# A change to a kernel

A Trainium2 kernel in raw Bass. Each change is traced through the code before it is run; then its result is given, and at the end why.

## The inputs

From the reference program:

~~~python
D_MODEL = 1024
BATCH = 1
SEQ = 1024
DEPTH = 2
N_META = 16
HEAD_DIM = 64
RWKV_HEADS = 8
RWKV_WIDTH = RWKV_HEADS * HEAD_DIM
DECAY_LORA = 64
ICLR_LORA = 64
GATE_LORA = 160
GN_EPS = 64e-5
MLA_HEADS = 8
QK_NOPE_DIM = 64
QK_ROPE_DIM = 32
V_HEAD_DIM = 64
Q_LORA_RANK = 256
KV_LORA_RANK = 256
ROPE_THETA = 10000.0
ATTN_BLOCK = 128
MLA_WIDTH = MLA_HEADS * V_HEAD_DIM
D_FF = 2816
CONV_WIDTH = 3
N_BRANCHES = 2
RWKV_COLS = 3 * RWKV_WIDTH + DECAY_LORA + ICLR_LORA + GATE_LORA
MLA_COLS = Q_LORA_RANK + KV_LORA_RANK + QK_ROPE_DIM
GATE_COLS = N_BRANCHES * D_MODEL
IN_COLS = RWKV_COLS + MLA_COLS + GATE_COLS
DEEPNORM_ALPHA = float((2 * DEPTH) ** 0.25)
DEEPNORM_BETA = float((8 * DEPTH) ** -0.25)
LN_EPS = 1e-5
RMS_EPS = 1e-6
kernel_name = "hybrid_rwkv7_mla_convffn_deepnorm"
~~~

The reference program's inputs, by name, type and shape:

~~~text
x: float32 [1, 1024, 1024]
meta_tokens: float32 [16, 1024]
ln_in_g: float32 [1024]
ln_in_b: float32 [1024]
w_in: float32 [2, 1024, 4416]
mu_shift: float32 [2, 1824]
w0: float32 [2, 512]
w_lora_up: float32 [2, 64, 512]
a0: float32 [2, 512]
a_lora_up: float32 [2, 64, 512]
g_lora_up: float32 [2, 160, 512]
k_k: float32 [2, 512]
k_a: float32 [2, 512]
r_k: float32 [2, 8, 64]
lnx_g: float32 [2, 512]
lnx_b: float32 [2, 512]
q_norm_g: float32 [2, 256]
w_uq: float32 [2, 256, 768]
kv_norm_g: float32 [2, 256]
w_uk: float32 [2, 256, 512]
w_uv: float32 [2, 256, 512]
w_proj_rwkv: float32 [2, 512, 1024]
w_proj_mla: float32 [2, 512, 1024]
w_out: float32 [2, 1024, 1024]
ln1_g: float32 [2, 1024]
ln1_b: float32 [2, 1024]
w_up: float32 [2, 1024, 5632]
conv_w: float32 [2, 3, 5632]
conv_b: float32 [2, 5632]
w_down: float32 [2, 2816, 1024]
ln2_g: float32 [2, 1024]
ln2_b: float32 [2, 1024]
~~~

## The kernel

This version passes the check below. Parts that the changes do not touch are left out, as marked.

~~~python
import itertools
import math
from contextlib import ExitStack
import concourse.bass as bass
from concourse import mybir
F32 = mybir.dt.float32
F32R = mybir.dt.float32r
ACT = mybir.ActivationFunctionType
ALU = mybir.AluOpType
AX = mybir.AxisListType
P = 128
DM = 1024
SEQ = 1024
META = 16
T = SEQ + META
DEPTH = 2
KD = DM // P
# ... lines 18 to 47 left out
TD = T // 2
TQ = TD // 2
KF = FT // 2
MF = KD // 2
ORDER = (1, 3, 5, 6, 7, 4, 2)
RING = 14
NU = len(ORDER) * MF
# ... lines 55 to 70 left out
    def __init__(self, sem, credit=0, step=1):
        self.sem, self.credit, self.step = sem, credit, step
    def of(self, n):
        return n * self.step + self.credit * self.step
    def give(self, eng):
        eng.sem_inc(self.sem, self.credit * self.step)
class Steps:
    def __init__(self, sem, names):
        self.sem, self.names, self.per, self.at = sem, list(names), len(names), 0
        assert len(set(self.names)) == self.per, self.names
    def give(self, eng):
        eng.sem_inc(self.sem, self.per)
    def did(self, ins, name):
        assert self.names[self.at] == name, (self.names[self.at], name)
        self.at = (self.at + 1) % self.per
        ins.then_inc(self.sem, 1)
    def of(self, i, name, back=0):
        value = i * self.per + (1 - back) * self.per + self.names.index(name) + 1
        assert not isinstance(value, int) or value > 0, (i, name, back)
        return value
class Phase:
    FIRST = 180
# ... lines 93 to 95 left out
    def __enter__(self):
        self.stack = ExitStack()
        self.sems = [self.stack.enter_context(self.nc.semaphore(n, num=self.FIRST + i)) for i, n in enumerate(self.names)]
        self.block_cm = self.nc.Block()
        self.block = self.block_cm.__enter__()
        return self.block, self.sems
    def __exit__(self, *e):
        self.block_cm.__exit__(*e)
        nums = sorted(s.num for s in self.sems)
# ... lines 105 to 107 left out
def build(nc, a, out):
# ... lines 109 to 117 left out
    def after(name, shape, dt=F32):
# ... lines 119 to 154 left out
    wsum_d = dram("wsum_scratch", [4, MF, P, KF, P])
# ... lines 156 to 190 left out
    def keep_warm(bank, n):
        for _ in range(n):
            nc.tensor.matmul(psum[0:CH, bank, 0:4 * CH], ident[0:CH, 0:CH], pair_mask[:, :], start=True, stop=True)
# ... lines 194 to 273 left out
    with Phase(nc, "const_loaded", "inv_loaded", "act_steps", "dve_steps", "pool_steps", "pe_tr", "pe_rows", "rows_loaded", "first0_in", "first1_in", "ident_in", "first_up", "diag_zero", "diag_in",
# ... lines 275 to 279 left out
        acts, dves, pools = Steps(act_s, act_names), Steps(dve_s, dve_names), Steps(pool_s, pool_names)
# ... lines 281 to 481 left out
    def landing(name, l, n):
        return landings.enter_context(nc.semaphore(f"{name}{l}", num=Phase.FIRST - 1 - Phase.LATE * l - n))
# ... lines 484 to 486 left out
    def layer(l):
# ... lines 488 to 556 left out
        dve_names = ["gd1pad", "n0", "n1", "ra", "rb", "rr", "n2", "n3"]
# ... lines 558 to 634 left out
        for n in range(-1, NS):
# ... lines 636 to 638 left out
            sums = sums_at(n) if n >= 0 else []
# ... lines 640 to 646 left out
            pe_n += row_names[2] + [f"M{x}_{G}" for x, G in shifts] + [f"RS{x}_{G}" for x, G in sums]
            pe_n += [f"O{m}" for m in outputs_at(n)] if n < 0 or not outputs_inside(n) else []
            act_n += [f"mc{x}_{G}_{e}" for x, G in shifts for e in range(2)]
            act_n += [f"rc{x}_{G}" for x, G in sums]
# ... lines 651 to 669 left out
        with Phase(nc, "raw0_loaded", "raw1_loaded", "hi_done", "split", "used", "act_steps", "dve_steps", "pe_tile",
# ... lines 671 to 674 left out
                   "t_pe_steps", "t_act_steps", "t_dve_steps", "t_pool_steps", "qk00_in", "qk01_in", "qk10_in", "qk11_in", "v0_in", "v1_in", "y0_out", "next_in", "next_hi", "next_lo", "pads", "next_tile") as (block, sm):
            hi_done, split, used = sm[2:5]
            l_acts, l_dves = Steps(sm[5], act_names), Steps(sm[6], dve_names)
            pe_tile, mla_w, kr_out, tables = sm[7:11]
            u_acts = Steps(sm[11], [f"cp{n}" for n in copied] + [f"v{c}" for c in range(NKB) if v_by_act(c)])
            u_dves = Steps(sm[12], [f"{x}{i}" for i in range(2) for x in ("ra", "rb", "rr")] + [f"v{c}" for c in range(NKB) if not v_by_act(c)])
# ... lines 681 to 684 left out
            pes, acts, dves, pools = Steps(sm[32], pe_n), Steps(sm[33], act_n), Steps(sm[34], dve_n), Steps(sm[35], pool_n)
            qk_in, v_in, y_out = (sm[36:38], sm[38:40]), sm[40:42], (sm[42], y_landed[l])
            next_in, next_hi, next_lo, pads, next_tile = sm[43:48]
# ... lines 688 to 810 left out
            def _(pool):
# ... lines 812 to 843 left out
                def add(n):
# ... lines 845 to 858 left out
                    elif c == 1 and G:
# ... lines 860 to 866 left out
                for n in range(NS):
# ... lines 868 to 870 left out
                    if quarter_at(n):
# ... lines 872 to 876 left out
                        nc.gpsimd.tensor_tensor(w_lo[u][:, cols], w_raw[u][:, cols], w_hi[u][:, cols], ALU.subtract).then_inc(next_lo, 1)
# ... lines 878 to 882 left out
            def _(pe):
# ... lines 884 to 890 left out
                if l == 0:
                    keep_warm(7, 2)
# ... lines 893 to 896 left out
                keep_warm(7, 2)
# ... lines 898 to 905 left out
                for n, (kind, i) in enumerate(tiles):
# ... lines 907 to 910 left out
                    elif n == 1:
                        pe.wait_ge(l_acts.sem, l_acts.of(0, "ln_k"))
                    elif kind == "kn" and i == 0:
# ... lines 914 to 1046 left out
                pe.wait_ge(next_lo, 8)
# ... lines 1048 to 1053 left out
            def _(act):
                l_acts.give(act)
                def latent_tile(n, u, t, slot):
                    act.wait_ge(used, u + 1)
                    if l and u < 2:
                        for dst, kind, name in ((latent[:, n, :], ACT.Copy, "cp"), (sq[slot][:, :], ACT.Square, "sq")):
                            for c in range(2):
                                at, q = c * TD, (TD // 2, (TP - TD) // 2)[c]
# ... lines 1062 to 1088 left out
                for m, n in enumerate(copied):
# ... lines 1090 to 1095 left out
                    elif m >= 2:
# ... lines 1097 to 1233 left out
        wsum = [place(f"wsum{i}", [P, 4, MF * P], F32, 229344 - (2 - i) * 16 * MF * P) for i in range(2)]
# ... lines 1235 to 1248 left out
        assert max(mix_end, gate_end) <= 229344 - 2 * 16 * MF * P
# ... lines 1250 to 1301 left out
        with Phase(nc, "raw0_loaded", "raw1_loaded", "hi_done", "split", "used", "act_pre", "dve_pre",
# ... lines 1303 to 1308 left out
            apre, dpre = Steps(sm[5], pre_act), Steps(sm[6], pre_dve)
            racts, rdves = Steps(sm[7], ["raw0", "raw1"]), Steps(sm[8], ["mu0", "d0", "m0", "mu1", "d1", "m1"])
# ... lines 1311 to 1314 left out
            sums = Steps(sm[15], [f"{n}{k}" for k in range(KF) for n in ("s1_", "s3_", "s2_", "s4_")])
            w_dn = a["w_down"][l]
            raw_in = [Count(s, 0, 16) for s in sm[16:18]]
            pes, acts, dves = Steps(sm[18], pe_n), Steps(sm[19], act_n), Steps(sm[20], dve_n)
# ... lines 1319 to 1328 left out
            def _(sp):
                def wsum_load(k):
# ... lines 1331 to 1333 left out
                    for q, (kb, mb) in enumerate(((0, 1), (0, 0), (1, 1), (1, 0))):
                        sp.dma_start(wsum[b][:, q, :], w_dn[(kb * KF + k) * P:(kb * KF + k + 1) * P, mb * MF * P:(mb + 1) * MF * P]).then_inc(wsum_in[b], 16)
                def wsum_store(k):
                    sp.wait_ge(sums.sem, sums.of(0, f"s4_{k}"))
# ... lines 1338 to 1341 left out
                for u in range(nt):
# ... lines 1343 to 1345 left out
                    elif u >= 2:
# ... lines 1347 to 1418 left out
            def _(pool):
                def weight_sums(k):
# ... lines 1421 to 1423 left out
                    sums.did(nc.gpsimd.tensor_tensor(a22, a21, a22, ALU.add), f"s1_{k}")
                    pool.wait_ge(sums.sem, sums.of(0, f"s1_{k}"))
                    sums.did(nc.gpsimd.tensor_tensor(a21, a11, a21, ALU.subtract), f"s3_{k}")
                    pool.wait_ge(sums.sem, sums.of(0, f"s3_{k}"))
                    sums.did(nc.gpsimd.tensor_tensor(a11, a22, a11, ALU.subtract), f"s2_{k}")
                    pool.wait_ge(sums.sem, sums.of(0, f"s2_{k}"))
                    sums.did(nc.gpsimd.tensor_tensor(a12, a12, a11, ALU.subtract), f"s4_{k}")
                used.give(pool)
                sums.give(pool)
# ... lines 1433 to 1439 left out
            def _(pe):
# ... lines 1441 to 1508 left out
                keep_warm(7, 2)
# ... lines 1510 to 1762 left out
        with Phase(nc, "pe_steps", "act_steps", "dve_steps", "chunk0_in", "chunk1_in", "chunk2_in", "inv0_in", "inv1_in", "zeros", "centre_done", "gate_high", "gate_low", "gate_moved") as (block, sm):
            centre_done, gate_high, gate_low, gate_moved = sm[9:13]
            pes, acts, dves = Steps(sm[0], pe_n), Steps(sm[1], act_n), Steps(sm[2], dve_n)
# ... lines 1766 to 1797 left out
            def _(pe):
# ... lines 1799 to 1816 left out
                def pairs(c, j):
# ... lines 1818 to 1820 left out
                    for e in range(2):
                        if j:
                            pe.wait_ge(dves.sem, dves.of(0, f"am{c}_{2 * (j - 1) + e}"))
                        elif c:
# ... lines 1825 to 1903 left out
                for k in range(-2, NC):
                    s, n, f = at_stage(k)
                    if k == -1:
                        keep_warm(7, 2)
# ... lines 1908 to 2082 left out
        db = after("db", [P, MF])
# ... lines 2084 to 2086 left out
        WP = MF * P
# ... lines 2088 to 2100 left out
        TB = 4 * MF * TD
        t_at = {1: (base + TB, base), 2: (base + 2 * TB + 64 + TB, base + 2 * TB + 64), 3: (TOP, TOP + TB), 4: (TOP + 3 * TB, TOP + 2 * TB)}
        assert t_at[2][0] + TB <= mid_at and t_at[4][0] + 2 * ROW <= 229344 and t_at[1][0] + 2 * ROW <= t_at[2][1]
        t_hi = {n: place(f"t{n}_hi", [P, MF, TD], F32R, at[0]) for n, at in t_at.items()}
        t_lo = {n: place(f"t{n}_lo", [P, MF, TD], F32R, at[1]) for n, at in t_at.items()}
        t_raw = {n: place(f"t{n}_raw", [P, MF, TD], F32, at[1]) for n, at in t_at.items()}
# ... lines 2107 to 2118 left out
        PAIR = 4 * TD
        dw_bytes = 4 * KF * P
        def pieces(name, n, at):
            his = place(f"{name}_hi", [P, n, TD], F32R, at)
            los = place(f"{name}_lo", [P, n, TD], F32R, at + n * PAIR)
            raws = place(f"{name}_raw", [P, n, TD], F32, at + n * PAIR)
# ... lines 2125 to 2132 left out
        xq = place("xq", [P, KF, TD], F32, 16512)
        zq = place("zq", [P, KF, TD], F32, 16512 + KF * PAIR)
        ring_c, raws_c = pieces("ring_c", 5, 16512 + 2 * KF * PAIR)
        assert 16512 + 2 * KF * PAIR + 10 * PAIR <= w_at
        yq = place("yq", [P, KF, TD], F32, TOP)
# ... lines 2138 to 2162 left out
        class ShiftedNorm:
            def __init__(self, sems, more, g_col, b_col, mean_bank, var_bank):
                self.pe = Steps(sems[0], ["C0", "C1", "C2", "mean", "sums", "var"])
                self.act = Steps(sems[1], [f"cc{b}" for b in range(NB)] + [f"sq{k}" for k in range(KD)] + ["dd", "ln", "rs"] + [f"hi{k}" for k in range(KD)] + more)
# ... lines 2167 to 2174 left out
                self.dve = Steps(sems[2], dve)
                self.g_col, self.b_col = g_col, b_col
                self.mean_bank, self.var_bank = mean_bank, var_bank
        def shift_pe(pe, n, b):
            n.pe.did(nc.tensor.matmul(psum[:, 6 + b % 2, 0:NW], ones[:, :], tot[:, nrange(b)], start=True, stop=True), f"C{b}")
        def shifted_pe(pe, n):
# ... lines 2181 to 2183 left out
            n.pe.did(last, "mean")
# ... lines 2185 to 2187 left out
            n.pe.did(last, "sums")
# ... lines 2189 to 2191 left out
            n.pe.did(last, "var")
            keep_warm(7, 10)
        def shifted_act(act, n):
            for b in range(NB):
                act.wait_ge(n.pe.sem, n.pe.of(0, f"C{b}"))
                n.act.did(nc.scalar.activation(c_mean[:, nrange(b)], psum[:, 6 + b % 2, 0:NW], ACT.Copy, scale=1.0 / (SHIFT * P)), f"cc{b}")
            for k in range(KD):
# ... lines 2199 to 2201 left out
                elif k == KD - 1:
# ... lines 2203 to 2226 left out
            n.dve.did(nc.vector.tensor_tensor(sq_sum[:, :], sq_sum[:, :], sq_tmp[j % 2][:, :], ALU.add), f"q{j}")
        def shifted_dve(dve, n):
            stt = nc.vector.scalar_tensor_tensor
            def corrected(k):
                n.dve.did(nc.vector.tensor_tensor(acc[:, k, :], d_last[:, :] if k == KD - 1 else acc[:, k, :], delta[:, :], ALU.subtract), f"s{k}")
            def scaled(k):
                dve.wait_ge(n.dve.sem, n.dve.of(0, f"s{k}"))
                n.dve.did(stt(acc[:, k, :], acc[:, k, :], vecs[:, n.g_col + k:n.g_col + k + 1], lrs[:, :], ALU.mult, ALU.mult), f"n{k}")
            n.dve.did(nc.vector.tensor_tensor(d_last[:, :], acc[:, KD - 1, :], c_mean[:, :], ALU.subtract), f"d{KD - 1}")
            dve.wait_ge(n.pe.sem, n.pe.of(0, "mean"))
            n.dve.did(stt(chunks3(delta[:, :]), n.mean_bank, 1.0 / DM, chunks3(c_mean[:, :]), ALU.mult, ALU.subtract), "delta")
            dve.wait_ge(n.dve.sem, n.dve.of(0, "delta"))
            corrected(0)
            dve.wait_ge(n.act.sem, n.act.of(0, "dd"))
            dve.wait_ge(n.pe.sem, n.pe.of(0, "var"))
            n.dve.did(stt(chunks3(lrs[:, :]), n.var_bank, 1.0 / DM, chunks3(dd[:, :]), ALU.mult, ALU.subtract), "v")
            for k in range(1, 4):
                corrected(k)
            dve.wait_ge(n.act.sem, n.act.of(0, "rs"))
            scaled(0)
            for k in range(KD):
                if k + 1 < KD:
                    if k + 1 > 3:
                        corrected(k + 1)
                    scaled(k + 1)
                dve.wait_ge(n.act.sem, n.act.of(0, f"hi{k}"))
                n.dve.did(stt(h_lo[:, k, :], acc[:, k, :], vecs[:, n.b_col + k:n.b_col + k + 1], h_hi[:, k, :], ALU.add, ALU.subtract), f"lo{k}")
        COLS = (slice(0, TD), slice(TD, TP))
        QUARTER = (TD // 2, (TP - TD) // 2)
        half_row = [place(f"half{i}", [P, TP - TD if i < 4 else TD], F32, TOP + (4 * (TP - TD) + 31) // 32 * 32 * i) for i in range(9)]
        e_tot, e_sqs, e_sqt, r_tot, r_mean, r_last, r_delta, r_dd = half_row[0], half_row[1], half_row[2:4], half_row[4], half_row[5], half_row[6], half_row[7], half_row[8]
        sqs, sqt = e_sqs[:, 0:TD], [t[:, 0:TD] for t in e_sqt]
        def quarters(ap):
            return ap.rearrange("p (b n) -> p b n", b=2)
        def acc_half(k, c):
            return acc[:, k, COLS[c]]
        def bank2(b, c):
            return psum[:, b:b + 2, 0:QUARTER[c]]
        def ones_half(bank, c, src, start, stop):
            n = QUARTER[c]
            for q in range(2):
                last = nc.tensor.matmul(psum[:, bank + q, 0:n], ones[:, :], src[:, q * n:(q + 1) * n], start=start, stop=stop)
# ... lines 2269 to 2275 stand in the diff
                act += ["sq7", "dd", "ln", "rs"]
                if final:
                    act += [f"b{k}" for k in range(5)] + ["ev0_1", "b5", "ev0_3", "b6", "b7", "ev1_1", "ev1_3"]
                else:
                    act += [f"b{k}" for k in range(KD)]
                self.act = Steps(sems[1], act)
                dve = [f"e_t{k}" for k in range(1, KD)] + ["e_c0", "e_c1"]
                for k in range(2, KD):
                    dve += [f"e_c{k}", f"e_q{k - 1}"]
                dve += [f"e_q{KD - 1}", "e_n0", "e_n1", "t1", "t2", "t3"] + [f"e_n{k}" for k in range(2, 6)] + ["t4", "e_n6", "e_n7"]
                dve += [f"d{k}" for k in range(5)] + ["q1", "q2", "t5", "d5", "q3", "q4"]
                dve += (["e_ev0_4", "e_ev0_6"] if final else ["e_lo0", "e_lo1"]) + ["t6", "d6"]
                dve += (["e_ev1_4", "e_ev1_6"] if final else []) + ["d7", "delta"] + ([] if final else ["e_lo2"]) + ["s0", "v"]
                dve += ["s1", "s2", "s3", "s4"] if final else [f"e_lo{k}" for k in range(3, KD)]
                if final:
                    dve += [f"n{k}" for k in range(4)] + ["s5", "n4", "s6", "n5", "ev0_0", "s7", "n6", "ev0_2", "n7", "ev1_0", "ev1_2"]
                else:
                    dve += ["n0", "s1", "n1"]
                    for k in range(KD):
                        dve += [f"lo{k}"] + ([f"s{k + 2}", f"n{k + 2}"] if k + 2 < KD else [])
                self.dve = Steps(sems[2], dve)
                self.g_col, self.b_col, self.final = g_col, b_col, final
        def mean_of_first(n):
            for c in range(NB):
                nc.tensor.matmul(n.mean_bank[:, c, :], ones[:, :], tot[:, nrange(c)], start=True, stop=False)
        def late_pe(pe, n, turned, u):
            if u == 21:
                pe.wait_ge(n.dve.sem, n.dve.of(0, f"e_t{KD - 1}"))
                n.pe.did(ones_half(4, 1, e_tot, True, True), "e_mean")
            if u == 25:
                pe.wait_ge(n.dve.sem, n.dve.of(0, "t3"))
                n.pe.did(ones_half(4, 0, r_tot, True, True), "C")
            if u in (26, 27) and n.final:
                h = u - 26
                for i in range(4, 8):
                    if h == 0:
                        pe.wait_ge(n.act.sem, n.act.of(0, "cc"))
                    else:
                        pe.wait_ge(n.act.sem, n.act.of(0, f"e_b{KD - 1}"))
                        who = (n.dve, n.act)[i % 2]
                        pe.wait_ge(who.sem, who.of(0, f"e_ev0_{i}"))
                    for k in range(4):
                        last = turn(4 * h + k, i, i)
                    last.then_inc(turned, 1)
# ... lines 2320 to 2325 stand in the diff
            def evict(h):
                for i in (5, 7):
                    act.wait_ge(turned, 4 * h + i - 3)
                    if h == 0:
                        act.wait_ge(p_lo.sem, p_lo.of(0, f"4_{KF - 1}"))
                    n.act.did(nc.scalar.activation(ot[h][i][:, :], psum[:, i, :], ACT.Copy), f"e_ev{h}_{i}")
            def normal(k):
                act.wait_ge(n.dve.sem, n.dve.of(0, f"e_n{k}"))
                if not n.final and k == 0:
                    act.wait_ge(p_lo.sem, p_lo.of(0, f"2_{KF - 1}"))
                dst = acc_half(k, 1) if n.final else h_hi[:, k, COLS[1]]
                n.act.did(nc.scalar.activation(dst, acc_half(k, 1), ACT.Identity, bias=vecs[:, n.b_col + k:n.b_col + k + 1]), f"e_b{k}")
            if u == 21:
                for k in range(KD):
                    act.wait_ge(n.dve.sem, n.dve.of(0, f"e_c{k}"))
                    if k >= 3:
                        act.wait_ge(n.dve.sem, n.dve.of(0, f"e_q{k - 2}"))
                    n.act.did(nc.scalar.activation((e_sqt[k % 2] if k else e_sqs)[:, :], acc_half(k, 1), ACT.Square), f"e_sq{k}")
            if u == 22:
                act.wait_ge(n.pe.sem, n.pe.of(0, "e_var"))
                n.act.did(nc.scalar.activation(quarters(e_tot[:, :]), bank2(6, 1), ACT.Ln, bias=EPS_LN, scale=1.0 / DM), "e_ln")
                act.wait_ge(n.act.sem, n.act.of(0, "e_ln"))
                n.act.did(nc.scalar.activation(e_tot[:, :], e_tot[:, :], ACT.Exp, scale=-0.5), "e_rs")
            if u == 24:
                for k in range(4):
                    normal(k)
            if u == 25:
                act.wait_ge(n.pe.sem, n.pe.of(0, "C"))
                n.act.did(nc.scalar.activation(quarters(r_mean[:, :]), bank2(4, 0), ACT.Copy, scale=1.0 / (4 * P)), "cc")
                for k in range(4, KD):
                    normal(k)
                for k in range(3):
                    squared(act, n, k)
            if u == 26:
                for k in range(3, 5):
                    squared(act, n, k)
                if not n.final:
                    for s in range(2):
                        next_high(s)
                squared(act, n, 5)
                if n.final:
                    evict(0)
            if u == 27:
                squared(act, n, 6)
                if n.final:
                    evict(1)
        def squared(act, n, k):
# ... lines 2373 to 2375 left out
            elif k == KD - 1:
                act.wait_ge(n.dve.sem, n.dve.of(0, "q4"))
            n.act.did(nc.scalar.activation((sqs, sqt[1], sqt[0], sqt[1], sqt[0], sqt[1], e_tot[:, 0:TD], sqt[0])[k][:, :], r_last[:, :] if k == KD - 1 else acc_half(k, 0), ACT.Square), f"sq{k}")
        def late_dve(dve, n, turned, u):
# ... lines 2380 to 2382 left out
            def summed_square(name, sq, before):
# ... lines 2384 to 2386 left out
                total_, one = (e_sqs, e_sqt) if name[0] == "e" else (sqs, sqt)
                n.dve.did(tt(total_[:, :], total_[:, :], one[int(name[-1]) % 2][:, :], ALU.add), name)
            def total(k):
                if k > 1:
                    mine(f"t{k - 1}")
                if k > 3:
                    dve.wait_ge(ddn.sem, ddn.of(0, taken_name(2, k - 4)))
                if k == 4:
                    dve.wait_ge(n.pe.sem, n.pe.of(0, "C"))
                n.dve.did(tt(r_tot[:, :], acc_half(0, 0) if k == 1 else r_tot[:, :], acc_half(k, 0), ALU.add), f"t{k}")
            def scaled(k):
                dve.wait_ge(n.act.sem, n.act.of(0, "e_rs"))
                n.dve.did(stt(acc_half(k, 1), acc_half(k, 1), vecs[:, n.g_col + k:n.g_col + k + 1], e_tot[:, :], ALU.mult, ALU.mult), f"e_n{k}")
# ... lines 2400 to 2410 left out
            if u in (16, 20):
                dve.wait_ge(p_lo.sem, p_lo.of(0, f"7_{KF - 1}"))
                dve.wait_ge(ddn.sem, ddn.of(0, taken_name(6 if u == 16 else 7, MF - 1)))
                for k in range(1, 4) if u == 16 else range(4, KD):
                    if k > 1:
                        mine(f"e_t{k - 1}")
                    n.dve.did(tt(e_tot[:, :], acc_half(4, 1) if k == 1 else e_tot[:, :], acc_half((k + 4) % KD, 1), ALU.add), f"e_t{k}")
            if u == 21:
                dve.wait_ge(n.pe.sem, n.pe.of(0, "e_mean"))
# ... lines 2420 to 2427 left out
            if u == 24:
                dve.wait_ge(ddn.sem, ddn.of(0, taken_name(4, MF - 1)))
# ... lines 2430 to 2433 left out
            if u == 25:
                total(4)
                for k in range(6, KD):
                    scaled(k)
                for k in range(5):
                    deviated(k)
                summed_square("q1", "sq1", None)
                summed_square("q2", "sq2", "q1")
            if u == 26:
                total(5)
                deviated(5)
                summed_square("q3", "sq3", "q2")
                summed_square("q4", "sq4", "q3")
                if n.final:
                    evict(0)
                else:
                    for k in range(2):
                        low_half(dve, n, k, "e_")
            if u == 27:
                total(6)
                deviated(6)
                if n.final:
                    evict(1)
        def low_half(dve, n, k, e):
            c = 1 if e else 0
            dve.wait_ge(n.act.sem, n.act.of(0, f"{e}b{k}"))
            n.dve.did(nc.vector.scalar_tensor_tensor(h_lo[:, k, COLS[c]], acc_half(k, c), vecs[:, n.b_col + k:n.b_col + k + 1], h_hi[:, k, COLS[c]],
                                                     ALU.add, ALU.subtract), f"{e}lo{k}")
        def next_part(s, c, k, w, x, first, last):
            n = QUARTER[c]
            for q in range(2):
                at = c * TD + q * n
                ins = nc.tensor.matmul(psum[:, (0, 4)[s] + 2 * c + q, 0:n], wtile(w[s], KD)(k), x[:, k, at:at + n], start=first, stop=last)
            return ins
        def tail_pe(pe, n, turned, next_lo, next_up):
            def high_parts(s, ks):
                for k in ks:
                    for w in (w_hi, w_lo):
                        next_part(s, 1, k, w, h_hi, k == 0 and w is w_hi, False)
            pe.wait_ge(n.dve.sem, n.dve.of(0, "t6"))
            if n.final:
                for x_, i in (("dve", 4), ("act", 5)):
# ... lines 2476 to 2496 stand in the diff
                keep_warm(2, 10)
                pe.wait_ge(n.act.sem, n.act.of(0, "e_ev1_7"))
                pe.wait_ge(n.dve.sem, n.dve.of(0, "e_ev1_6"))
                for k in range(KD):
                    pe.wait_ge(n.act.sem, n.act.of(0, f"b{k}"))
                    for i in range(4):
                        last = turn(k, i, ((2, 3, 6, 7), (0, 1, 4, 5))[k // 4][i])
# ... lines 2504 to 2510 stand in the diff
                    next_part(s, 1, k, w_hi, h_lo, False, k == KD - 1)
            pe.wait_ge(n.dve.sem, n.dve.of(0, "v"))
            for k in range(KD):
                pe.wait_ge(n.act.sem, n.act.of(0, f"b{k}"))
                for s in range(2):
                    for w in (w_hi, w_lo):
                        next_part(s, 0, k, w, h_hi, k == 0 and w is w_hi, False)
                pe.wait_ge(n.dve.sem, n.dve.of(0, f"lo{k}"))
                for s in range(2):
                    last = next_part(s, 0, k, w_hi, h_lo, False, k == KD - 1)
                    if k == KD - 1:
                        last.then_inc(next_up, 1)
            pe.wait_ge(next_up, 2)
        def tail_act(act, n, turned):
            squared(act, n, 7)
            act.wait_ge(n.dve.sem, n.dve.of(0, "delta"))
            n.act.did(nc.scalar.activation(r_dd[:, :], r_delta[:, :], ACT.Square), "dd")
            act.wait_ge(n.dve.sem, n.dve.of(0, "v"))
            n.act.did(nc.scalar.activation(r_tot[:, :], r_tot[:, :], ACT.Ln, bias=EPS_LN), "ln")
            act.wait_ge(n.act.sem, n.act.of(0, "ln"))
            n.act.did(nc.scalar.activation(r_tot[:, :], r_tot[:, :], ACT.Exp, scale=-0.5), "rs")
            def normal(k):
                act.wait_ge(n.dve.sem, n.dve.of(0, f"n{k}"))
                dst = acc_half(k, 0) if n.final else h_hi[:, k, COLS[0]]
                n.act.did(nc.scalar.activation(dst, acc_half(k, 0), ACT.Identity, bias=vecs[:, n.b_col + k:n.b_col + k + 1]), f"b{k}")
            def evict(h, i):
                act.wait_ge(turned, 8 + 4 * h + i + 1)
                n.act.did(nc.scalar.activation(ot[h][i][:, :], psum[:, ((2, 3, 6, 7), (0, 1, 4, 5))[h][i], :], ACT.Copy), f"ev{h}_{i}")
            if not n.final:
                for k in range(KD):
                    normal(k)
                return
            for k in range(5):
                normal(k)
            evict(0, 1)
            normal(5)
            evict(0, 3)
            normal(6)
            normal(7)
            evict(1, 1)
            evict(1, 3)
        def tail_dve(dve, n, turned):
# ... lines 2553 to 2563 left out
            dve.wait_ge(ddn.sem, ddn.of(0, taken_name(2, MF - 1)))
            n.dve.did(tt(r_last[:, :], acc_half(KD - 1, 0), r_mean[:, :], ALU.subtract), "d7")
            dve.wait_ge(n.pe.sem, n.pe.of(0, "mean"))
            n.dve.did(stt(quarters(r_delta[:, :]), bank2(4, 0), 1.0 / DM, quarters(r_mean[:, :]), ALU.mult, ALU.subtract), "delta")
            if not n.final:
# ... lines 2569 to 2572 left out
            dve.wait_ge(n.pe.sem, n.pe.of(0, "var"))
            n.dve.did(stt(quarters(r_tot[:, :]), bank2(0, 0), 1.0 / DM, quarters(r_dd[:, :]), ALU.mult, ALU.subtract), "v")
            if n.final:
# ... lines 2576 to 2615 left out
        tsum_n = [f"{n}_{k}" for n in (1, 3, 2, 4) for k in range(MF)]
        thi_n = [f"{n}_{k}" for n in (3, 2, 1, 4) for k in range(MF)]
        tlo_n = [f"{n}_{k}" for n in (2, 1, 3) for k in range(MF)]
        TARGETS = {1: ((1, 0), (1, 1), (0, 0), (0, 1)), 5: ((1, 1), (0, 1)), 6: ((1, 1), (0, 0), (0, 1)),
                   7: ((0, 0), (0, 1)), 3: ((1, 1),), 4: ((0, 0),), 2: ((1, 0),)}
        down_units = [(x, i, j) for x, i in enumerate(ORDER) for j in range(MF)]
        pdn_n, ddn_n = [], []
        for x, i, j in down_units:
            pdn_n += [f"x{i}_{k}" for k in range(KF)] if j == MF - 1 else [f"d{i}_{j}"]
# ... lines 2625 to 2627 left out
        def done_name(i, j):
            return f"x{i}_{KF - 1}" if j == MF - 1 else f"d{i}_{j}"
        def taken_name(i, j):
            return f"d{i}_{j}_{len(TARGETS[i]) - 1}"
        def down_bank(u):
            return (0, 2, 4, 6)[u % 4] if u < 20 else (0, 2)[u % 2]
        with Phase(nc, "m_raw0_loaded", "m_raw1_loaded", "m_hi_done", "m_split", "m_used", "o_steps", "n1_pe", "n1_act", "n1_dve",
                   "raw0_loaded", "raw1_loaded", "hi_done", "split", "early_in", "pe_steps", "act_steps", "dve_steps", "pads", "x_rest_in",
                   "n2_pe", "n2_act", "n2_dve", "next0_in", "next1_in", "next_hi", "next_lo", "ab_done", "pe_down", "dve_down",
# ... lines 2637 to 2641 left out
            outs = Steps(sm[5], ["r0", "t0", "r1", "t1"])
# ... lines 2643 to 2645 left out
            pes, acts, dves = Steps(sm[14], pe_n), Steps(sm[15], act_n), Steps(sm[16], dve_n)
            pads, x_rest_in = sm[17:19]
            n2 = HalfNorm(sm[19:22], V_L2G, V_L2B, l + 1 == DEPTH)
            next_in, next_hi, next_lo = sm[22:24], sm[24], sm[25]
            ab_done = sm[26]
            pdn, ddn = Steps(sm[27], pdn_n), Steps(sm[28], ddn_n)
            f_out, early_split = sm[45:47], sm[47]
            slot_in, slot_hi, slot_lo = sm[48:51], Steps(sm[51], [f"w{u}" for u in range(NU)]), Steps(sm[52], [f"w{u}" for u in range(NU)])
            p_hi, p_sum, p_lo = Steps(sm[53], piece_n), Steps(sm[54], sum_n), Steps(sm[55], piece_n)
            ring_in, x_q_in, y_q_in, z_q_in = sm[56:58], sm[58], sm[59], sm[60:62]
            eva, evd, ssum = Steps(sm[62], eva_n), Steps(sm[63], evd_n), Steps(sm[64], ssum_n)
            w_his, w_los = Steps(sm[65], wpiece_n), Steps(sm[66], wpiece_n[:7] + [f"t4_{k}" for k in range(MF)] + wpiece_n[7:])
            tsum, this, tlos = Steps(sm[67], tsum_n), Steps(sm[68], thi_n), Steps(sm[69], tlo_n)
            raw_g_in, raw_v_in, acc_out, acc_in = sm[70], sm[71], sm[72], sm[73:75]
            NQ = RT * NB // 2
            gp = Steps(sm[29], [f"S{j}" for j in range(RT)] + [f"q{q}" for q in range(NQ)])
            ga = Steps(sm[30], ["sq0", "sq1", "sq2", "ln0", "sq3", "ln1", "xh1", "ln2", "ln3", "xh3", "wg", "w96"]
                       + [f"rs{j}" for j in range(RT)] + [f"hi{j}" for j in range(RT)])
            gd = Steps(sm[31], ["xh0", "xl0", "xh2", "xl1", "xl2", "xl3", "wg", "w96", "z0", "n0", "b0", "z1", "g0", "g1", "n1", "b1",
                                "z2", "g2", "g3", "lo0", "n2", "b2", "z3", "g4", "g5", "lo1", "n3", "b3",
# ... lines 2666 to 2668 left out
            m1s = Steps(sm[39], ["m0", "z0"] + [f"{n}{k + (n != 'lo')}" for k in range(KD - 1) for n in ("m", "z", "lo")] + [f"lo{KD - 1}"])
# ... lines 2670 to 2689 left out
            def down_source(i, j):
# ... lines 2691 to 2693 left out
                return w_dn_v[:, kb * KF:(kb + 1) * KF, mb * MF * P + j * P:mb * MF * P + (j + 1) * P]
            def quarter(lo, hi, kb, c):
                return f_d[kb * KF + lo:kb * KF + hi, :, c * TD:(c + 1) * TD].rearrange("k p t -> p k t")
# ... lines 2697 to 2702 left out
            def _(sp):
# ... lines 2704 to 2761 left out
                def down_unit(u):
# ... lines 2763 to 2765 left out
                    elif u == 1:
                        sp.wait_ge(w_los.sem, w_los.of(0, f"{A22}_{LAST}"))
                    elif u == 2:
                        sp.wait_ge(pes.sem, pes.of(0, f"P7_{LAST}"))
                    elif u == 3:
                        sp.wait_ge(pes.sem, pes.of(0, f"P4_{LAST}"))
                    elif u == 5:
# ... lines 2773 to 2818 left out
                for u in range(3, NU):
# ... lines 2820 to 2835 left out
                if l + 1 < DEPTH:
# ... lines 2837 to 2839 left out
                    for s in range(2):
                        sp.wait_ge(next_lo, s + 1)
                        sp.dma_start(kview(KD)(w_raw[s]), first_unit(l + 1, 2 + s)).then_inc(next_in[s], 16)
                    sp.wait_ge(next_lo, 3)
# ... lines 2844 to 2847 left out
                else:
                    for tiles, e in ((range(4, 8), "e_"), (range(4), "")):
                        for h in range(2):
                            for i in tiles:
                                who = (n2.dve, n2.act)[i % 2]
# ... lines 2853 to 2856 left out
            def _(pool):
# ... lines 2858 to 2890 left out
                for p in FAST:
# ... lines 2892 to 2894 left out
                    if p == NCONV:
                        for k in range(MF):
                            pool.wait_ge(this.sem, this.of(0, f"4_{k}"))
                            w_los.did(nc.gpsimd.tensor_tensor(t_lo[4][:, k, :], t_raw[4][:, k, :], t_hi[4][:, k, :], ALU.subtract), f"t4_{k}")
                for u in range(NU):
# ... lines 2900 to 2902 left out
                if l + 1 < DEPTH:
                    for s in range(2):
                        pool.wait_ge(next_hi, s + 1)
                        nc.gpsimd.tensor_tensor(w_lo[s][:, :], w_raw[s][:, :], w_hi[s][:, :], ALU.subtract).then_inc(next_lo, 1)
                    pool.wait_ge(next_hi, 3)
                    nc.gpsimd.tensor_tensor(w_lo3[2][:, :], w_raw[0][:, :], w_hi3[2][:, :], ALU.subtract).then_inc(next_lo, 1)
            @block.tensor
            def _(pe):
                def up_products(p):
                    if p == 0:
                        pe.wait_ge(split.sem, split.of(2))
                        two_products(w_hi, w_lo, high_ready, low_ready, lambda last, s: pes.did(last, f"{'gv'[s]}0"))
                        keep_warm(6, 3)
# ... lines 2916 to 2922 left out
                def block_product(p, q, bank, hi, lo, more, free, ready=None):
                    pe.wait_ge(w_los.sem, w_los.of(0, f"{q}_{p}"))
                    pe.wait_ge(*free)
                    for k in range(MF):
# ... lines 2927 to 2932 left out
                        for n, (w, x_) in enumerate(((w_h, hi), (w_h, lo), (w_l_, hi))):
                            for c in range(2):
                                last = nc.tensor.matmul(psum[:, bank + c, 0:TQ], w, x_(k)[:, c * TQ:(c + 1) * TQ], start=(not more and k == 0 and n == 0),
                                                        stop=(k == MF - 1 and n == 2), skip_group_check=True)
                    pes.did(last, f"{PRODUCTS[q]}_{p}")
                def h_block(kb, c):
                    return [lambda k, t=t: t[:, kb * MF + k, c * TD:(c + 1) * TD] for t in (h_hi, h_lo)]
# ... lines 2940 to 2953 left out
                def down_product(u, tiles=range(KF)):
                    x, i, j = down_units[u]
                    w_h, w_l_, _ = slot_of(u)
                    b = down_bank(u)
                    if tiles[0] == 0:
                        pe.wait_ge(slot_lo.sem, slot_lo.of(0, f"w{u}"))
                        if u < 4:
                            if u == 1:
                                pe.wait_ge(evd.sem, evd.of(0, f"U2_{LAST}"))
                            else:
                                pe.wait_ge(evd.sem, evd.of(0, (f"C21_{LAST}", "", f"C12_{LAST}", f"C12_{LAST}")[0 if down_bank(u) == 6 else 2]))
                        else:
                            pe.wait_ge(ddn.sem, ddn.of(0, taken_name(*down_units[u - (4 if u < 22 else 2)][1:])))
                    for k in tiles:
                        if j == 0:
                            pe.wait_ge(p_lo.sem, p_lo.of(0, f"{i}_{k}"))
                        hi, lo, _ = ring_slot(x, k)
                        for q, (w, t) in enumerate(((w_h, hi), (w_h, lo), (w_l_, hi))):
                            for c in range(2):
                                last = nc.tensor.matmul(psum[:, b + c, 0:TQ], w[:, k * P:(k + 1) * P], t[:, c * TQ:(c + 1) * TQ],
                                                        start=(k == 0 and q == 0), stop=(k == KF - 1 and q == 2))
                        if j == MF - 1:
                            pdn.did(last, f"x{i}_{k}")
                    if j < MF - 1 and tiles[-1] == KF - 1:
                        pdn.did(last, f"d{i}_{j}")
# ... lines 2979 to 3013 left out
                for j in range(RT):
                    variance(j)
                for k in range(KD):
                    free = (ga.sem, ga.of(0, f"ln{k + 2}")) if k < 2 else (gd.sem, gd.of(0, f"z{k - 2}"))
                    merged(k, k % 2, RT, x_hi, x_lo, free, x_ready if k == 0 else None)
                    if 1 <= k <= NQ:
                        gate_chunks(k - 1)
                for s in range(2):
                    merged(KD + s, s, RT, y_hi, y_lo, (gd.sem, gd.of(0, f"z{KD - 2 + s}")), y_ready if s == 0 else None)
                for k in range(2, KD):
                    merged(KD + k, k % 2, RT, y_hi, y_lo, (m1s.sem, m1s.of(0, f"m{k - 2}")))
                for s in range(2):
                    pe.wait_ge(h_summed, KD + 2 * s + 2)
                    merged(2 * KD + s, s, KD, m_hi, m_lo, (m1s.sem, m1s.of(0, f"m{KD - 2 + s}")), m_ready if s == 0 else None)
                n1.pe.give(pe)
                def shift_inside(k):
                    if k == 0:
                        pe.wait_ge(outs.sem, outs.of((SHIFT - 1) // 2, f"t{(SHIFT - 1) % 2}"))
                        shift_pe(pe, n1, 0)
                        shift_pe(pe, n1, 1)
                    if k == 3:
                        pe.wait_ge(n1.act.sem, n1.act.of(0, "cc0"))
                        shift_pe(pe, n1, 2)
                for i in range(HALF - 2):
                    for s in range(2):
                        merged(i * 2 + (2 * KD + 2 + s), s, KD, m_hi, m_lo, (outs.sem, outs.of(i, f"r{s}")), shift_inside if i * 2 + 2 + s == SHIFT + 1 else None)
                def mean_inside(k):
                    if k == KD - 3:
                        pe.wait_ge(outs.sem, outs.of(HALF - 1, "t0"))
                        mean_of_first(n1)
                for s in range(2):
                    merged(3 * KD - 2 + s, s, KD, m_hi, m_lo, (outs.sem, outs.of(HALF - 2, f"r{s}")), mean_inside if s else None)
                shifted_pe(pe, n1)
                for p in CONV:
                    up_products(p)
                for p in FAST:
                    fast_products(p)
                for tiles in (range(6), range(6, KF)):
                    for u in range(2):
                        down_product(u, tiles)
                n2.pe.give(pe)
# ... lines 3055 to 3063 stand in the diff
            @block.scalar
            def _(act):
                acts.give(act)
                ga.give(act)
                def square(j):
                    ga.did(nc.scalar.activation(grs[:, j, :], y[:, j, :], ACT.Square), f"sq{j}")
                def log(j):
                    act.wait_ge(gp.sem, gp.of(0, f"S{j}"))
                    ga.did(nc.scalar.activation(chunks3(grs[:, j, :]), pset[1 - j % 2], ACT.Ln, bias=EPS_GN, scale=1.0 / HD), f"ln{j}")
                def x_high(k):
                    act.wait_ge(*x_landed(k))
                    ga.did(nc.scalar.activation(x_hi[:, k, :], x_raw[:, k, :], ACT.Copy), f"xh{k}")
                square(0)
                square(1)
                square(2)
                log(0)
                square(3)
                log(1)
                x_high(1)
                log(2)
                log(3)
                x_high(3)
                act.wait_ge(stored, GATE_UP)
                ga.did(nc.scalar.activation(wg_hi[:, :], wg_raw[:, :], ACT.Copy), "wg")
                ga.did(nc.scalar.activation(w96[g_rows, :], w96_raw[g_rows, :], ACT.Copy), "w96")
                for j in range(RT):
                    act.wait_ge(ga.sem, ga.of(0, f"ln{j}"))
                    ga.did(nc.scalar.activation(grs[:, j, :], grs[:, j, :], ACT.Exp, scale=-0.5), f"rs{j}")
                for j in range(RT):
                    act.wait_ge(gd.sem, gd.of(0, f"g{NB * j + NB - 1}"))
                    ga.did(nc.scalar.activation(y_hi[:, j, :], gt[j % 2][:, :], ACT.Copy), f"hi{j}")
                act.wait_ge(gd.sem, gd.of(0, f"lo{RT - 1}"))
                for k in range(KD):
                    act.wait_ge(m1s.sem, m1s.of(0, f"z{k}"))
                    nc.scalar.activation(m_hi[:, k, :], z[:, k, :], ACT.Copy).then_inc(m_rounded, 1)
                n1.act.give(act)
                shifted_act(act, n1)
                nc.scalar.activation(ab[:, :], vecs[:, V_L1B:V_L1B + KD], ACT.Copy, scale=ALPHA).then_inc(ab_done, 1)
                act.wait_ge(ab_done, 1)
                def carried(part):
                    act.wait_ge(acc_in[part], 16 * len((BACK_FIRST, BACK_LAST)[part]))
# ... lines 3105 to 3122 left out
                def region_free(act):
                    act.wait_ge(tsum.sem, tsum.of(0, f"4_{MF - 1}"))
# ... lines 3125 to 3141 left out
                def first_out(p):
                    act.wait_ge(pes.sem, pes.of(0, f"P1_{p}"))
                    act.wait_ge(dves.sem, dves.of(0, f"t0v{p - 2}" if p > NCONV else "t0g1"))
                    eva.did(nc.scalar.activation(two(row(p, "uv")[:, 2:2 + TD]), psum[:, 0:2, 0:TQ], ACT.Copy), f"R1_{p}")
                def gate_out_(p):
# ... lines 3147 to 3149 left out
                    eva.did(nc.scalar.activation(two(row(p, "ug")[:, 2:2 + TD]), psum[:, 0:2, 0:TQ], ACT.Copy), f"C11_{p}")
                def weight_high(p, q):
                    if q in (A11, A12):
                        act.wait_ge(raw_g_in, 16 * (p - NCONV + 1))
                    elif q == A22:
# ... lines 3155 to 3160 left out
                def t_high(n):
                    if n == 1:
                        act.wait_ge(dves.sem, dves.of(0, "f0"))
                    elif n == 4:
                        act.wait_ge(f_out[0], 16)
                    for k in range(MF):
# ... lines 3167 to 3172 left out
                def piece_high(x, k):
# ... lines 3174 to 3182 left out
                    elif i == 3:
                        act.wait_ge(z_q_in[part(k)], 16)
                    elif i == 2:
# ... lines 3186 to 3238 left out
                n2.act.give(act)
# ... lines 3240 to 3243 left out
                for u, (x, i, j) in enumerate(down_units):
# ... lines 3245 to 3251 left out
                    if 4 <= u + 2 < NU:
                        slot_high(u + 2)
                    late_act(act, n2, turned, u, next_high)
# ... lines 3255 to 3258 left out
                tail_act(act, n2, turned)
            @block.vector
            def _(dve):
                stt = nc.vector.scalar_tensor_tensor
                dves.give(dve)
                ddn.give(dve)
# ... lines 3265 to 3361 left out
                for k in range(KD):
# ... lines 3363 to 3372 left out
                    if k == SHIFT:
                        dve.wait_ge(n1.pe.sem, n1.pe.of(0, f"C{NB - 1}"))
# ... lines 3375 to 3388 left out
                nc.vector.tensor_tensor(db[:, :], vecs[:, V_L1B + MF:V_L1B + KD], vecs[:, V_L1B:V_L1B + MF], ALU.subtract).then_inc(pads, 1)
# ... lines 3390 to 3405 left out
                def token_sum(n, k):
                    b11, b12, b21, b22 = (acc[:, k + MF * kb, c * TD:(c + 1) * TD] for kb in range(2) for c in range(2))
# ... lines 3408 to 3411 left out
                    elif n == 3:
                        ins = stt(out, b22, db[:, k:k + 1], b12, ALU.add, ALU.subtract)
                    elif n == 2:
                        dve.wait_ge(tsum.sem, tsum.of(0, f"3_{k}"))
                        ins = stt(out, b11, vecs[:, at:at + 1], t_raw[3][:, k, :], ALU.add, ALU.add)
                    else:
                        dve.wait_ge(tsum.sem, tsum.of(0, f"2_{k}"))
                        ins = stt(out, b21, vecs[:, at + MF:at + MF + 1], t_raw[2][:, k, :], ALU.add, ALU.subtract)
                    tsum.did(ins, f"{n}_{k}")
                def token_low(n):
                    for k in range(MF):
# ... lines 3423 to 3425 left out
                        elif n == 2:
                            dve.wait_ge(tsum.sem, tsum.of(0, f"4_{k}"))
                        tlos.did(nc.vector.tensor_tensor(t_lo[n][:, k, :], t_raw[n][:, k, :], t_hi[n][:, k, :], ALU.subtract), f"{n}_{k}")
                def weight_sum(p, n):
# ... lines 3430 to 3435 left out
                    elif n == 2:
# ... lines 3437 to 3441 left out
                    elif n == 3:
# ... lines 3443 to 3449 left out
                def block_sum(p, name):
                    uv0, uv1, ug1 = (two(row(p, x_)[:, 2 + c * TD:2 + (c + 1) * TD]) for x_, c in (("uv", 0), ("uv", 1), ("ug", 1)))
# ... lines 3452 to 3466 left out
                def piece_sum(i, k):
# ... lines 3468 to 3472 left out
                    elif i == 6:
                        dve.wait_ge(p_lo.sem, p_lo.of(0, f"5_{k}"))
                    elif i == 4:
# ... lines 3476 to 3478 left out
                def down_taken(u):
                    x, i, j = down_units[u]
                    dve.wait_ge(pdn.sem, pdn.of(0, done_name(i, j)))
                    if x:
                        dve.wait_ge(ddn.sem, ddn.of(0, taken_name(ORDER[x - 1], j)))
                    else:
                        dve.wait_ge(n1.act.sem, n1.act.of(0, f"acc{j + MF}"))
                    b = down_bank(u)
                    for q, (first, c) in enumerate(TARGETS[i]):
                        t = acc[:, j + MF * first, c * TD:(c + 1) * TD].rearrange("p (b n) -> p b n", b=2)
                        ddn.did(nc.vector.tensor_tensor(t, t, psum[:, b:b + 2, 0:TQ], ALU.add), f"d{i}_{j}_{q}")
                for n in (1, 3):
                    for k in range(MF):
                        token_sum(n, k)
                conv(0, "g")
                for n in (2, 4):
                    for k in range(MF):
# ... lines 3496 to 3536 left out
                n2.dve.give(dve)
                for u, (x, i, j) in enumerate(down_units):
# ... lines 3539 to 3551 left out
                    late_dve(dve, n2, turned, u)
                down_taken(NU - 1)
                tail_dve(dve, n2, turned)
# ... lines 3555 to 3601 left out
~~~

## The check

Each version is built for the chip and then run in the instruction-level simulator with its race detector on. The run must end, and the outputs must be finite and agree with the reference within bounds. A version can fail by a data race, a semaphore race, a deadlock, NaN or inf, wrong values, a read of memory that it has not written, or a refusal by the build. The simulator fills memory that was never written with NaN and refuses most reads of bytes that still belong to an earlier tile.

## Change 1, to the kernel above

~~~diff
--- before.py
+++ after.py
@@ -2269,7 +2269,7 @@
             return last
         class HalfNorm:
             def __init__(self, sems, g_col, b_col, final):
-                self.pe = Steps(sems[0], ["e_mean", "e_var", "C", "mean", "sums", "var"])
+                self.pe = Steps(sems[0], ["e_mean", "e_var", "C"] + (["sums", "mean"] if final else ["mean", "sums"]) + ["var"])
                 act = [f"e_sq{k}" for k in range(KD)] + ["e_ln", "e_rs"] + [f"e_b{k}" for k in range(4)]
                 act += ["cc"] + [f"e_b{k}" for k in range(4, KD)] + ["sq0", "sq1", "sq2", "sq3", "sq4", "sq5"]
                 act += (["e_ev0_5", "e_ev0_7"] if final else []) + ["sq6"] + (["e_ev1_5", "e_ev1_7"] if final else [])
@@ -2320,6 +2320,17 @@
         def late_var(pe, n):
             pe.wait_ge(n.dve.sem, n.dve.of(0, f"e_q{KD - 1}"))
             n.pe.did(ones_half(6, 1, e_sqs, True, True), "e_var")
+        def late_sums(pe, n):
+            pe.wait_ge(ddn.sem, ddn.of(0, taken_name(2, MF - 2)))
+            pe.wait_ge(n.dve.sem, n.dve.of(0, "q4"))
+            ones_half(0, 0, sqs, True, False)
+            pe.wait_ge(n.act.sem, n.act.of(0, "sq5"))
+            ones_half(0, 0, sqt[1], False, False)
+            if n.final:
+                last_sum(pe, n)
+        def last_sum(pe, n):
+            pe.wait_ge(n.act.sem, n.act.of(0, "sq6"))
+            n.pe.did(ones_half(0, 0, e_tot[:, 0:TD], False, False), "sums")
         def turn(k, i, bank):
             return nc.tensor.transpose(psum[:, bank, k % 4 * P:(k % 4 + 1) * P], acc[:, k, META + i * P:META + (i + 1) * P], ident[:, :])
         def late_act(act, n, turned, u, next_high):
@@ -2476,21 +2487,10 @@
                     who = {"dve": n.dve, "act": n.act}[x_]
                     pe.wait_ge(who.sem, who.of(0, f"e_ev1_{i}"))
             ones_half(4, 0, r_tot, True, False)
-            if not n.final:
-                pe.wait_ge(next_lo, 2)
-                pe.wait_ge(n.act.sem, n.act.of(0, f"e_b{KD - 1}"))
-                high_parts(1, range(4))
             pe.wait_ge(ddn.sem, ddn.of(0, taken_name(2, MF - 1)))
             n.pe.did(ones_half(4, 0, acc_half(KD - 1, 0), False, True), "mean")
-            pe.wait_ge(n.dve.sem, n.dve.of(0, "q4"))
-            ones_half(0, 0, sqs, True, False)
-            pe.wait_ge(n.act.sem, n.act.of(0, "sq6"))
-            ones_half(0, 0, sqt[1], False, False)
-            n.pe.did(ones_half(0, 0, e_tot[:, 0:TD], False, False), "sums")
-            if n.final:
-                keep_warm(2, 2)
-            else:
-                high_parts(1, range(4, KD))
+            if not n.final:
+                last_sum(pe, n)
             pe.wait_ge(n.act.sem, n.act.of(0, "sq7"))
             n.pe.did(ones_half(0, 0, sqt[0], False, True), "var")
             if n.final:
@@ -2504,7 +2504,10 @@
                         if k % 4 == 3:
                             last.then_inc(turned, 1)
                 return
-            high_parts(0, range(KD))
+            pe.wait_ge(next_lo, 2)
+            pe.wait_ge(n.act.sem, n.act.of(0, f"e_b{KD - 1}"))
+            for s in (1, 0):
+                high_parts(s, range(KD))
             for k in range(KD):
                 pe.wait_ge(n.dve.sem, n.dve.of(0, f"e_lo{k}"))
                 for s in range(2):
@@ -3055,9 +3058,13 @@
                 for u in range(2, NU):
                     late_pe(pe, n2, turned, u)
                     if u == 22:
-                        down_product(u, range(6))
+                        down_product(u, range(9))
                         late_var(pe, n2)
-                        down_product(u, range(6, KF))
+                        down_product(u, range(9, KF))
+                    elif u == NU - 1:
+                        down_product(u, range(9))
+                        late_sums(pe, n2)
+                        down_product(u, range(9, KF))
                     else:
                         down_product(u)
                 tail_pe(pe, n2, turned, next_lo, next_up)
~~~

### Trace

**Step 1, the diff in order.**
- Hunk 1: the `self.pe` names become e_mean, e_var, C, sums, mean, var when final. Non-final keeps mean, sums, var.
- Hunk 2: new `late_sums` and `last_sum` on TensorE. They write PSUM banks 0 and 1 from `sqs`, `sqt[1]` and `e_tot`, and wait on `ddn`, q4, sq5 and sq6.
- Hunk 3: `tail_pe` loses the early `high_parts(1, range(4))`, the q4 and sq6 waits, the two `sqs`/`sqt[1]` sums, `keep_warm(2, 2)` and `high_parts(1, range(4, KD))`. Non-final calls `last_sum` after "mean".
- Hunk 4: the waits `next_lo, 2` and `e_b7` move after "var"; then `high_parts` runs for s=1 and s=0.
- Hunk 5: unit 22 splits at 9 instead of 6. Unit NU-1 splits at 9 with `late_sums` inside.

**Step 2, constants and banks.** D_FF is 2816, so 22 tiles and KF = 11; KD = 8, MF = 4, NU = 28. Units 24..27 are `ORDER[6] = 2`, j = 0..3. `down_bank(26)` is 0 (banks 0, 1) and `down_bank(27)` is 2 (banks 2, 3). `late_sums` writes banks 0 and 1 while unit 27's group is open in 2 and 3. Can its `start=True` damage that group? The Trainium skill's PSUM page says the first matmul of a group clears bits only in the bank holding its output, so banks 2 and 3 keep theirs.

**Step 3, is bank 0/1 free at `late_sums`?** Unit 26's product is added out by `down_taken(26)`, whose only step is `d2_2_0`. `taken_name(2, MF - 2)` is `d2_2_0`, since `TARGETS[2]` has one entry. The wait is on the VectorE instruction that read the bank, so neither a collision nor an overwrite remains. `C` and `cc` use banks 4 and 5, `e_var` 6 and 7, and the final transposes of units 26 and 27 use 4..7. The next reader of banks 0 and 1 is "v", after "var".

**Step 4, the split product.** For u = 27, `tiles[0]` is 0 in the first call, so the slot and bank waits run; they are skipped in the second. j = 3, so `pdn` names x2_0..x2_8 and then x2_9, x2_10 come in list order. `start` occurs only at k = 0 and `stop` at k = 10. For u = 22, j = 2: `d{i}_{j}` is signalled only where `tiles[-1] == KF - 1`, in the second call. Both cover 0..10 once.

**Step 5, operands of the sums.** By the buffer tuple, sq1, sq3, sq5 go to `sqt[1]`, sq2 and sq4 to `sqt[0]`, sq6 to `e_tot`, sq7 to `sqt[0]`. `sqs` is complete at q4, which `late_sums` awaits. `sqt[1]` last changes at sq5, also awaited; the old code awaited sq6 there, which was stronger than needed. `e_tot` is awaited by sq6 in `last_sum`. Does anything rewrite them before the matmul reads? sq7 writes `sqt[0]`, which the moved sums do not read; no later printed write touches the other three. The body of `squared` before its activation is partly unseen, but the diff does not alter it.

**Step 6, does the wait on sq6 inside unit 27 close a cycle (final)?** ScalarE does sq6 first in `late_act(27)`, ahead of `evict(1)`. By name it needs d6, from `late_dve(27)`: `total(6)` waits `taken_name(2, 2)`, again unit 26. `down_taken(NU - 1)` stands after the VectorE loop, so `late_dve(27)` is not behind unit 27's completion. Lines 3539 to 3551 are left out, but that trailing call shows unit 27 is taken later. Before it, ScalarE's `evict(0)` at u = 26 waits `turned`, raised by `late_pe(26)`, which precedes unit 26's product. VectorE's `evict(0)` has the same source. `late_pe(27)` waits `e_b7` and the e_ev0 steps, all from iteration 26 or earlier. No edge returns to tiles 9 and 10 of unit 27.

**Step 7, q4 and sq5.** On VectorE at u = 26: t5, d5, q3, q4. `total(5)` needs `taken_name(2, 1)`, unit 25. ScalarE runs sq3, sq4, then `next_high` if non-final, then sq5. `next_high` feeds on loads; nothing printed ties it to the end of unit 27, though its body is left out. TensorE at tile 9 waits only on earlier products' consumers.

**Step 8, step order on `n.pe`.** Final: e_mean (u=21), e_var (22), C (25), sums (27), then mean and var in `tail_pe`. This matches the new list. Non-final: mean is signalled, then `last_sum` signals sums, then var. This matches too. Waits such as `n.pe.of(0, "mean")` recompute their index, so final "mean" becomes one higher and cannot be met by "sums" alone.

**Step 9, the late unit 22 variance.** `late_var` waits e_q7, produced at u = 21. ScalarE's `e_ln` and VectorE's later scaling wait for `e_var`. Tiles 0..8 of unit 22 depend on slots and unit 20's bank (`u - 2`), with no `p_lo` wait because j is 2. The delay adds no cycle.

**Step 10, non-final tail.** Sequence: t6, `r_tot` sum, taken(2,3), mean on banks 4 and 5, sq6 and sums, sq7 and var on 0 and 1, then `next_lo` 2 and `e_b7`. `high_parts(1)` writes banks 6 and 7, whose last reader `e_ln` lies before e_b7 on ScalarE. `high_parts(0)` writes 2 and 3, free after `taken_name(2, MF - 1)`, a wait that was kept. Each opens its group at k = 0 with `w_hi` and closes it after `e_lo7`. Then `v` is awaited before the c = 0 parts write 0, 1, 4, 5; "v" follows delta on VectorE, so the mean bank has been read.

Do VectorE or ScalarE need the moved products before "var"? delta needs mean, v needs var, sq7 needs d7 and q4; `e_lo` needs `e_b`. None needs `high_parts`. The `next_lo` increments come from the pool in order, and the moved wait still precedes every read of `w_lo`.

**Step 11, final tail remainder.** `keep_warm(2, 2)` is removed and carried no wait. `keep_warm(2, 10)` writes bank 2 after the kept wait on `taken_name(2, MF - 1)`. The q4 and sq6 waits left the tail, but both stand earlier on the same TensorE queue in `late_sums`. Between sums and var nothing writes banks 0 and 1: unit 27 uses 2 and 3, mean uses 4 and 5. The transposes into 0, 1, 4 and 5 come after b4, behind v.

**Step 12, names.** `late_sums` calls `last_sum`, `ones_half`, `ddn` and `taken_name` at run time, when all are bound. The operands have the same dtypes and shapes as the moved calls.

**Step 13, weighing.** No fault was found. The riskiest new access is `ones_half(0, 0, sqs, True, False)` into banks 0 and 1 during unit 27; `pe.wait_ge(ddn.sem, ddn.of(0, taken_name(2, MF - 2)))` closes it. The remaining doubt is a cycle through unseen lines of the VectorE or ScalarE loop around iteration 27. The forecast is a pass.

Verdict before the run: it passes the check (chance of passing: 88 in 100).

### Result

The version passed the check. It also gave the right result on a Trainium2 chip.

## Why change 1 passed

A near version failed with a data race:

~~~text
RaceCondition: Single-core race (core 0)
READ(half3_10473) without proper synchronization with prior op WRITE(half3_10473) which is Activation instruction #974, but this READ is only synchronized with Activation instructions through #971.
Prior Instruction I-20111 : ACT Activation wait:S[n2_dve]>=126 out=[dt.float32@half3_10473_set:[[524, 128], [1, 520]]] in=[dt.float32@acc_10382_set+5220:[[8352, 128], [1, 520]], 0, 1, 0] func=ActivationFunctionType.Square  update:S[n2_act]++1
[cut]
~~~

From that version to this one:

~~~diff
--- before.py
+++ after.py
@@ -2325,4 +2325,5 @@
             pe.wait_ge(n.dve.sem, n.dve.of(0, "q4"))
             ones_half(0, 0, sqs, True, False)
+            pe.wait_ge(n.act.sem, n.act.of(0, "sq5"))
             ones_half(0, 0, sqt[1], False, False)
             if n.final:
~~~

The place most easily broken is the read of `sqt[1]` in `late_sums`, because the sum now runs inside unit 27. The old tail awaited "sq6" first, and ScalarE does sq5 before sq6, so that wait covered sq5 as well.

In the new code "q4" makes `sqs` complete, but q4 consumes sq4 from `sqt[0]`. It does not order TensorE after sq5, which overwrites `sqt[1]`. The line `pe.wait_ge(n.act.sem, n.act.of(0, "sq5"))` does.

The near version differs only by that line. Its message names `half3`, which is `half_row[3]`, hence `e_sqt[1]` and `sqt[1]`. The writer is a Square of `acc` at offset 5220 = 5 × 1044, so k = 5: sq5, ScalarE instruction #974. The read was ordered only through #971. Likely #971 is sq4, with two `next_high` instructions between, which points to the non-final layer; the message does not name these.

The deciding rule comes from the code and the message: a reader on another engine must have a wait that covers the step that last writes its operand. The banks are kept right by the wait on `taken_name(2, MF - 2)`, unit 26, since unit 27 uses banks 2 and 3. A version without that wait: not run.

The trace in hindsight. The forecast was right. Step 5 decided it: it recounts the buffer tuple, finds sq5 as the last writer of `sqt[1]`, and names the wait. Step 13 ranked the bank access as riskiest; the near version shows that the buffer read also needed its own wait. Step 7 is false in "waits only on earlier products' consumers": at tile 9 TensorE also waits for q4, sq5 and, when final, sq6. Steps 6, 7 and 9 rest partly on left-out lines: the VectorE loop and `evict`, `next_high`, and the e_q steps placed at u = 21. The pass settles the doubt about a cycle around iteration 27 for the simulator, and the separate chip result settles it for the chip run.

To carry over. When partial sums move to an earlier point and a later, stronger wait is split up, list for each buffer its last writer before the read and check that a wait that covers that writer's step remains.
